# A change to a kernel

A Trainium2 kernel in Tile. Each change is traced through the code before it is run; then its result is given, and at the end why.

## The inputs

From the reference program:

~~~python
D_MODEL = 1024
BATCH = 1
SEQ = 256
DEPTH = 1
CHUNK = 64
Q_BLOCK = 2 * CHUNK
HEAD_DIM = 64
N_FOX_HEADS = 8
N_SB_HEADS = 8
FOX_WIDTH = N_FOX_HEADS * HEAD_DIM
SB_WIDTH = N_SB_HEADS * HEAD_DIM
MIX_WIDTH = FOX_WIDTH + SB_WIDTH
IN_COLS = 3 * FOX_WIDTH + N_FOX_HEADS + 3 * SB_WIDTH
PEER_HEADS = 8
PEER_N_KEYS = 128
PEER_N_EXPERTS = PEER_N_KEYS * PEER_N_KEYS
PEER_TOPK = 16
PEER_D_KEY = 256
PEER_HALF = PEER_D_KEY // 2
PEER_TOKEN_BLOCK = 128
N_MOD = 6
EPS = 1e-6
DEPTH_2 = 2
N_EVEN = (DEPTH_2 + 1) // 2
N_ODD = DEPTH_2 // 2
DIFF_HEADS = 4
DIFF_QK_DIM = 64
DIFF_V_DIM = 2 * DIFF_QK_DIM
ATTN_Q_BLOCK = 128
MOBA_HEADS = 4
MOBA_HEAD_DIM = 128
MOBA_BLOCK = 256
MOBA_TOPK = 3
MOBA_Q_CHUNK = 64
DIFF_QK_W = DIFF_HEADS * 2 * DIFF_QK_DIM
DIFF_V_W = DIFF_HEADS * DIFF_V_DIM
MOBA_W = MOBA_HEADS * MOBA_HEAD_DIM
HY_IN_W = 2 * DIFF_QK_W + DIFF_V_W + 3 * MOBA_W
HY_MIX_W = DIFF_V_W + MOBA_W
GLA_HEADS = 4
GLA_K_W = D_MODEL // 2
GLA_V_W = D_MODEL
GLA_GATE_RANK = 16
def setup_inputs(seed=0):
    out = dict(first_inputs(seed))
    for name, value in second_inputs(seed + 1).items():
        if name != "x":
            out[name + "_2"] = value
    return out
def setup_inputs(seed=0):
    import zlib
    import numpy as np
    out = dict(_drawn_inputs(seed))
    spreads = {}
    factors = {'diff_lambda_2': 4.63, 'diff_subln_2': 8.0, 'gla_b_gate_2': 8.0, 'gla_norm_2': 8.0}
    for name, (base, spread) in spreads.items():
        noise = np.random.default_rng([zlib.crc32(name.encode()), seed]).standard_normal(out[name].shape)
        drawn = base * np.exp(spread * noise) if base else spread * noise
        out[name] = jnp.asarray(drawn.astype(out[name].dtype))
    for name, factor in factors.items():
        out[name] = (out[name] * factor).astype(out[name].dtype)
    return out
~~~

## The kernel

This version passes the check below. Parts that the changes do not touch are left out, as marked.

~~~python
import math
from contextlib import ExitStack
import concourse.bass as bass
from concourse import act_sets
from concourse import mybir
F32 = mybir.dt.float32
F32R = mybir.dt.float32r
BF16 = mybir.dt.bfloat16
U32 = mybir.dt.uint32
U8 = mybir.dt.uint8
AF = mybir.ActivationFunctionType
ALU = mybir.AluOpType
AX = mybir.AxisListType
P = 128
T = 256
D = 1024
KD = 8
NEG = -1e30
ALPHA = 4 ** 0.25
NEX = 7
NEX2 = 4
GQ = 2
PACE = (3, 1)
NW1 = 4
NDG = 6
NATT = 4
HD = 64
LATE = [None, None] + ["wx"] * 4
NBIG = 10
EXP_LN = [s.name for s in act_sets.SETS].index("natural_log_exp_and_others")
_COLS = [("c", 8), ("b_ada", 48), ("g_mix", 8), ("g_ffn", 8), ("g_fox", 1), ("g_sb", 1), ("b_f", 1),
         ("b_gate", 4), ("gla_norm", 2), ("subln", 1), ("mg", 16), ("mb", 16), ("fg", 16), ("fb", 16), ("g_fin", 8)]
_CO = {}
# ... lines 34 to 38 left out
_CC = [("ident", 128), ("foxm", 128), ("sbm", 128), ("negu", 128), ("ones", 128), ("nones", 128),
# ... lines 40 to 43 left out
    _KO[_n] = (_o, _w)
    _o += _w
NCONST = _o
LEVELS = [64, 32, 16, 8, 4, 2, 1, 0]
class Kern:
# ... lines 49 to 55 stand in the diff
        self.n += 1
        return f"{s}_{self.n}"
    def t(self, pool, shape, dt=F32, tag=None, bufs=None):
        return pool.tile(shape, dt, name=self.nm(tag), tag=tag, **({} if bufs is None else {"bufs": bufs}))
    def pa(self):
# ... lines 61 to 68 left out
    def col(self, name, j=0, w=1):
        o, _ = _CO[name]
        return self.cols[:, o + j:o + j + w]
    def cst(self, name):
        o, w = _KO[name]
        return self.const[:, o:o + w]
    def load(self, src):
        raw = self.t(self.pw, [P, 1024], F32, "raw", bufs=4)
        self.loaded = self.nc.sync.dma_start(raw, src)
        return raw
# ... lines 79 to 88 stand in the diff
        else:
# ... lines 90 to 110 stand in the diff
               for k in range(KD)]
        self.last = ins[-1]
        return ins
    def rows(self, acc, W, XT, tb, first, last, halves=(0, 1)):
        mm = self.nc.tensor.matmul
        xh = XT[0][:, tb * P:(tb + 1) * P]
        xl = XT[1][:, tb * P:(tb + 1) * P]
        ops = [(xh, W[0]), (xh, W[1]), (xl, W[0])]
        ins = []
        for i, (x, w) in enumerate(ops):
            for hf in halves:
                ins.append(mm(acc[hf], x, w[:, hf * 512:(hf + 1) * 512], start=first and i == 0, stop=last and i == 2))
        return ins
    def rows_exact(self, acc, W, x, first, last):
        for hf in range(2):
            self.nc.tensor.matmul(acc[hf], x, W[:, hf * 512:(hf + 1) * 512], start=first, stop=last)
    def modulate(self, X, blocks, a, b, back):
        nc = self.nc
        for g in range(0, KD, 4):
            tp = self.pg()
            for j in range(4):
                nc.tensor.transpose(tp[:, j * P:(j + 1) * P], blocks[g + j], self.cst("ident"))
            for j in range(4):
                k, src = g + j, tp[:, j * P:(j + 1) * P]
                if j % 2:
                    nc.vector.tensor_scalar(X[:, k, :], src, a[:, k:k + 1], b[:, k:k + 1], op0=ALU.mult, op1=ALU.add)
                else:
                    nc.scalar.activation(X[:, k, :], src, AF.Identity, scale=a[:, k:k + 1], bias=b[:, k:k + 1])
        for g in range(0, KD, 4):
            tp = self.pg()
            for j in range(4):
                nc.tensor.transpose(tp[:, j * P:(j + 1) * P], X[:, g + j, :], self.cst("ident"))
            nc.scalar.copy(back[:, g * P:(g + 4) * P], tp)
    def accumulate(self, num, stag, W, X, done, early=0, pin=6, prev=lambda n, tb: ()):
        acc = [[self.pacc() for _ in range(2)] for _ in range(2)]
        held, begun = [], []
        for n in range(num):
            x = X(n)
            l = n - (num - stag)
            w = W(n, l if l >= 0 else None)
# ... lines 151 to 154 left out
            self.after(front[0], prev(n, 0))
            begun += front
            if early and n == early - 1:
                self.after(begun[6], self.turned)
            if early - 1 <= n < num - stag:
                for n, w, x in held:
                    self.after(self.rows(acc[1], w, x, 1, n == 0, n == num - 1)[0], prev(n, 1))
                held = []
        self.turned, self.front = [], front[-1]
        if done:
            done(0, acc[0])
        for hf in range(2):
            for j, (n, w, x) in enumerate(held):
                mm = self.rows(acc[1], w, x, 1, n == 0, n == num - 1, (hf,))[0]
                self.after(mm, prev(n, 1))
                if hf and j == pin:
                    self.after(mm, self.turned)
# ... lines 172 to 190 stand in the diff
            for tb in range(2):
                ts = slice(tb * P, (tb + 1) * P)
                for b, W in held:
                    for k in range(2):
                        xh, xl = X[0][:, 2 * b + k, ts], X[1][:, 2 * b + k, ts]
                        begun.append(mm(acc[tb], xh, W[0][:, k, :], start=b + k == 0, stop=False))
                        begun.append(mm(acc[tb], xh, W[1][:, k, :], start=False, stop=False))
                        begun.append(mm(acc[tb], xl, W[0][:, k, :], start=False, stop=b == 3 and k == 1))
            held = []
        self.after(begun[8], self.turned)
        for tb in range(2):
            put(tb, acc[tb])
    def rsqrt(self, v, n, r=None):
# ... lines 204 to 211 left out
        if r is not None:
# ... lines 213 to 215 left out
        nc.vector.scalar_tensor_tensor(out, t, 1.5, z, op0=ALU.add, op1=ALU.mult)
        return out
    def xtiles(self):
        return (self.t(self.px, [P, KD, T], F32R, "xh"), self.t(self.px, [P, KD, T], F32R, "xl"))
    def transpose_split(self, X, blocks, tb, ks, a, b=None):
        nc = self.nc
        hi, lo = X
        ts = slice(tb * P, (tb + 1) * P)
        for g in range(0, len(ks), 4):
            tp = self.pg()
            for j in range(g, min(g + 4, len(ks))):
                self.turned.append(nc.tensor.transpose(tp[:, (j - g) * P:(j - g + 1) * P], blocks[j], self.cst("ident")))
            n = min(4, len(ks) - g)
            f = self.t(self.ps, [P, 4, P], F32, "xf", bufs=2)
            for j in range(n):
                k = ks[g + j]
                src = tp[:, j * P:(j + 1) * P]
# ... lines 233 to 242 left out
            kk = slice(ks[g], ks[g] + st * (n - 1) + 1, st)
# ... lines 244 to 251 left out
    def exp_ln_tables(self, prev):
        nc = self.nc
        load = nc.scalar.add_instruction(mybir.InstLoadActFuncSet(
            name=nc.get_next_instruction_name(), ins=[], outs=[], act_func_set_id=EXP_LN))
        self.after(load, prev)
    def after(self, ins, prev):
        for p in prev:
            self.tc.add_manual_dep(ins.ins, p.ins.name, mybir.DependencyInfo(
                mybir.DependencyClass.NoSync, mybir.DependencyReason.DATA), reason="order")
    def rms_rows(self, x, eps, out):
# ... lines 262 to 266 left out
        nc.vector.tensor_scalar(v, ss, 1.0 / D, eps, op0=ALU.mult, op1=ALU.add)
        r = self.rsqrt(v, 1)
        nc.vector.tensor_scalar(out, x, r, None, op0=ALU.mult)
    def bcast_row(self, src):
        b = self.t(self.pq, [P, D], F32, "bc", bufs=2)
        self.nc.sync.dma_start(b, src.to_broadcast([P, D]))
        return b
    def run(self, upto=99):
        nc, tc = self.nc, self.tc
        PS = bass.MemoryType.PSUM
        with ExitStack() as es:
# ... lines 278 to 284 left out
            self.psg = pool("psg", 2, space=PS)
            self.psc = pool("psc", 4, space=PS)
            self.pd = pool("pd", 1, space=bass.MemoryType.DRAM)
            self.setup()
# ... lines 289 to 295 stand in the diff
                for n, phase in enumerate((self.hybrid, lambda: self.ffn(0), self.gla, lambda: self.ffn(1))):
                    if upto < 3 + n:
                        return
                    with tc.tile_pool(name=f"p{n}", bufs=1) as self.pe:
                        phase()
    def setup(self):
        nc, A = self.nc, self.A
# ... lines 303 to 307 left out
        for tb in range(2):
# ... lines 309 to 314 left out
    def mod_steps(self, j, acc):
        nc = self.nc
        for k, w in enumerate(self.pairs(self.A["w_ada"][j // 5])):
            if k == 0:
                nc.vector.tensor_scalar(acc, w, self.cs[:, k:k + 1], None, op0=ALU.mult)
            else:
                nc.vector.scalar_tensor_tensor(acc, w, self.cs[:, k:k + 1], acc, op0=ALU.mult, op1=ALU.add)
# ... lines 322 to 343 left out
        for k, _ in enumerate(self.mod_steps(j, acc)):
# ... lines 345 to 350 left out
    def first_block(self, es):
        nc, tc, A = self.nc, self.tc, self.A
        mixing = self.tc.tile_pool(name="pe", bufs=1, side="right")
        self.pe = self.ph = mixing.__enter__()
        self.nh = 2
        self.cs = self.t(self.pc, [P, 8], F32, "cs")
        self.cb = self.t(self.po, [P, D], F32, "xt", bufs=2)
        silu = nc.scalar.activation(self.cs, self.col("c", 0, 8), AF.Silu)
        self.exp_ln_tables([silu])
        for hf in range(2):
            ps = self.pacc()
            for r in range(4):
                nc.tensor.matmul(ps[:, r * P:(r + 1) * P], self.cs[:, 4 * hf + r:4 * hf + r + 1].to_broadcast([P, P]),
                                 self.cst("ident"), start=True, stop=True)
            nc.vector.tensor_copy(self.cb[:, hf * 512:(hf + 1) * 512], ps)
        xn = []
        for tb in range(2):
            o = self.t(self.pe, [P, D], F32, "gt") if tb else self.t(self.po, [P, D], F32, "xn")
            self.rms_rows(self.x[tb], 1e-6, o)
            xn.append(o)
        nc.vector.tensor_copy(self.identb, self.cst("ident"))
        nc.vector.tensor_copy(self.foxmb, self.cst("foxm"))
        nc.vector.tensor_copy(self.sbmb, self.cst("sbm"))
        xT = self.t(self.pe, [P, KD, T], F32, "V")
        for tb in range(2):
            for g in range(0, KD, 4):
                tp = self.pacc()
                for j in range(4):
                    nc.tensor.transpose(tp[:, j * P:(j + 1) * P], xn[tb][:, (g + j) * P:(g + j + 1) * P], self.cst("ident"))
                (nc.vector.tensor_copy if g else nc.scalar.copy)(xT[:, g:g + 4, tb * P:(tb + 1) * P],
                                                                 tp.rearrange("p (k t) -> p k t", k=4))
        X = self.xtiles()
        vacc = [[self.pacc() for _ in range(2)] for _ in range(2)]
        quad = [self.pa(), self.pa()]
        sc1 = self.t(self.pe, [P, 8], F32, "sc1")
        nc.vector.tensor_scalar(sc1, self.col("b_ada", 8, 8), 1.0, None, op0=ALU.add)
        ada = [w for k in range(2) for w in self.pairs(A["w_ada_t"][0, k])]
        for k in range(KD):
            mp = self.t(self.ps, [P, 2], F32, "m2", bufs=3)
            if k > 1:
                ada += list(self.pairs(A["w_ada_t"][0, k]))
            for n in range(2):
                self.mod_dot(ada[2 * k + n], mp[:, n:n + 1])
            ab = self.t(self.pe, [P, 2], F32, "ab", bufs=3)
            nc.vector.tensor_tensor(ab[:, 0:1], mp[:, 0:1], self.col("b_ada", k), ALU.add)
            nc.vector.scalar_tensor_tensor(ab[:, 1:2], mp[:, 1:2], sc1[:, k:k + 1], self.col("g_mix", k),
                                           op0=ALU.add, op1=ALU.mult)
            f = self.t(self.po, [P, T], F32, "w1", bufs=NW1)
# ... lines 399 to 402 left out
            if k % 2 == 0:
                qw = [w.rearrange("p (k q n) -> p k q n", k=2, q=4) for w in self.wblock(A["w_in_q"][k // 2])]
            for q in range(4):
# ... lines 406 to 408 left out
                kw = dict(skip_group_check=True)
                mm(out, L[0], xk[0], start=k == 0 and q % 2 == 0, stop=False, **kw)
                mm(out, L[0], xk[1], start=False, stop=False, **kw)
                mm(out, L[1], xk[0], start=False, stop=k == KD - 1, **kw)
            W = self.load(A["w_in_v"][k])
            for tb in range(2):
                self.rows_exact(vacc[tb], W, f[:, tb * P:(tb + 1) * P], k == 0, k == KD - 1)
        def ft(i):
            ps = self.pa()
            self.feat(ps[:, :T], A["w_in_f"][i], X)
            return ps[:, :T]
        def qtile(ps):
            qs = [self.t(self.pe, [P, 2, P], F32, f"q{tb}", bufs=(8 if tb else 3)) for tb in range(2)]
            for tb in range(2):
                for j in range(2):
                    nc.scalar.mul(qs[tb][:, j, :], ps[:, tb * P:(tb + 1) * P], self.cst("qm")[:, j:j + 1])
# ... lines 425 to 445 left out
        V = self.t(self.pe, [P, 2, D], F32, "V")
        for tb in range(2):
            for hf in range(2):
                (nc.vector.tensor_copy if hf else nc.scalar.copy)(V[:, tb, hf * 512:(hf + 1) * 512], vacc[tb][hf])
        V = [V[:, 0], V[:, 1]]
        a2, b2 = (self.t(self.pc, [P, 8], F32, n) for n in ("a2", "b2"))
        gt1 = self.t(self.pe, [P, D], F32, "gt")
        def mods():
            yield from self.mod_affine("g_ffn", a2, b2)
            yield from self.mod_bcast_steps(2, gt1, self.t(self.po, [P, D], F32, "xn"))
        def unit(i, tb, Y, pool, tpool):
# ... lines 457 to 463 left out
            self.mix_norm(i, o[:, :256], S, Y)
            yield
        order = [0, 4, 1, 5, 2, 6, 3, 7]
        def out_proj(tb, Y):
            acc = [self.pacc() for _ in range(2)]
            ws = self.pairs(A["w_out"]) if tb == 0 else (self.load(A["w_out"][n]) for n in range(KD))
            for n, (k, W) in enumerate(zip(order, ws)):
                self.rows_exact(acc, W, Y[:, k, :], n == 0, n == KD - 1)
            x = self.x[tb]
            y = self.t(self.po, [P, D], F32, "xn")
            for hf in range(2):
                sl = slice(hf * 512, (hf + 1) * 512)
                nc.vector.tensor_tensor(y[:, sl], acc[hf], gt1[:, sl], ALU.mult)
                nc.vector.tensor_tensor(x[:, sl], y[:, sl], x[:, sl], ALU.add)
            o = self.t(self.po, [P, D], F32, "xn")
            self.rms_rows(x, 1e-6, o)
            if tb == 0:
                self.X2 = self.t(self.px, [P, 2, KD, P], F32, "xh")
            X2 = self.X2[:, tb]
            self.modulate(X2, self.cut(o), a2, b2, xt[tb])
            return X2
        steps, ahead = mods(), [0, 8, 8, 8]
        Y0 = self.t(self.po, [P, KD, P], F32, "xt", bufs=2)
        for i in range(4):
            if i:
                heads[i, 0] = [qtile(ft(4 * i - 3)), ktile(ft(4 * i - 2))]
                heads[i, 1] = [qtile(ft(4 * i - 1)), ktile(ft(4 * i))]
            else:
                heads[i, 1] = [sq0, ktile(ft(0))]
            for _ in range(ahead[i]):
                next(steps)
            for _ in unit(i, 0, Y0, self.pacc, self.pacc):
                pass
        xt = [self.t(self.po, [P, D], F32, "xt", bufs=2) for _ in range(2)]
        X2 = [out_proj(0, Y0), None]
        self.xt = xt
        qt = {}
        def query(tb, g):
            ps = self.pa()
            blocks = A["w_query"][4 * g:4 * g + 4]
            ws = self.pairs(blocks) if tb == 0 and g else (self.load(blocks[b]) for b in range(4))
            for b in range(4):
                W = next(ws).rearrange("p (k n) -> p k n", k=2)
                for k in range(2):
                    m = nc.tensor.matmul(ps, X2[tb][:, 2 * b + k, :], W[:, k, :], start=b + k == 0, stop=b == 3 and k == 1)
                    if tb == 0 and g and b + k == 0:
                        self.after(m, [self.scores])
            r = self.t(self.po, [P, 4, P], F32, "qr")
            nc.scalar.copy(r, ps.rearrange("p (f n) -> p f n", f=4))
            tp = self.pg()
            for j in range(4):
                nc.tensor.transpose(tp[:, j * P:(j + 1) * P], r[:, j, :], self.cst("ident"))
            q = self.t(self.po, [P, 4, P], F32, "qt", bufs=5)
            nc.scalar.copy(q, tp.rearrange("p (f t) -> p f t", f=4))
            qt[tb, g] = q
        def second():
            Y1 = self.t(self.px, [P, KD, P], F32, "xl")
            for i in range(4):
                yield from unit(i, 1, Y1, self.pa, self.pacc)
            X2[1] = out_proj(1, Y1)
            mixing.__exit__(None, None, None)
            self.ph = es.enter_context(tc.tile_pool(name="ph", bufs=1, side="right", reuse_waits="tile"))
# ... lines 526 to 531 left out
        def done(tb, acc):
            x = self.x[tb]
            y = self.t(self.po, [P, D], F32, "xn")
            for hf in range(2):
                sl = slice(hf * 512, (hf + 1) * 512)
                nc.vector.tensor_tensor(y[:, sl], acc[hf], gt2[:, sl], ALU.mult)
                nc.vector.tensor_tensor(y[:, sl], y[:, sl], x[:, sl], ALU.add)
            self.rms_rows(y, 1e-6, x)
            self.transpose_split(self.X3, self.cut(x), tb, range(KD), lambda k: self.col("g_fin", k))
# ... lines 541 to 543 left out
        rest, routed, acc, self.slot = second(), {}, {}, 0
        self.pex = None
        self.turned = []
        query(0, 0)
        for n in range(2):
            for _ in route(n):
                pass
        gt2 = self.t(self.po, [P, D], F32, "gt2")
        gate = self.mod_bcast_steps(5, gt2, self.t(self.po, [P, D], F32, "ex", bufs=NEX))
        for _ in range(KD - 1):
            next(gate)
        for g in range(1, 4):
            query(0, g)
        next(gate)
        for n in range(16):
            tb, h = divmod(n, 8)
            if h == 0:
                acc[tb] = [self.pacc() for _ in range(2)]
            nxt = route(n + 2) if n < 14 else iter(())
            for step, _ in enumerate(self.experts(tb, *routed.pop(n), acc[tb], h == 0, h == 7)):
                if step % PACE[0] == PACE[1]:
                    next(rest, None)
                next(nxt, None)
            for _ in nxt:
                pass
            if h == 7:
                if tb == 0:
                    self.turned = []
                    self.X3 = self.xtiles()
                else:
                    self.exp_ln_tables([self.dg])
                done(tb, acc[tb])
        self.ring.__exit__(None, None, None)
    def mix_norm(self, i, o, S, Y):
        nc = self.nc
        per = lambda t: t.rearrange("p (h d) -> p h d", h=4)
        m = self.t(self.pe, [P, 256], F32, "mix", bufs=2)
        nc.scalar.activation(m, o, AF.Square)
        ss = self.t(self.ps, [P, 8], F32, "hss")[:, :4]
        nc.vector.tensor_reduce(ss, per(m), AX.X, ALU.add)
        v = self.t(self.ps, [P, 8], F32, "hv")[:, :4]
        nc.vector.scalar_tensor_tensor(v, S, 1e-6, S, op0=ALU.mult, op1=ALU.mult)
        nc.vector.scalar_tensor_tensor(v, ss, 1.0 / HD, v, op0=ALU.mult, op1=ALU.add)
        f = self.rsqrt(v, 4)
        nc.vector.tensor_tensor(per(m), per(o), f.unsqueeze(2).to_broadcast([P, 4, HD]), ALU.mult)
        tp = self.pg()
        for kind in range(2):
            nc.tensor.transpose(tp[:, kind * P:(kind + 1) * P], m[:, kind * P:(kind + 1) * P], self.cst("ident"))
        for kind, gain in enumerate((self.col("g_fox"), self.col("g_sb"))):
            k, src = i + 4 * kind, tp[:, kind * P:(kind + 1) * P]
            nc.scalar.mul(Y[:, k, :], src, gain)
    def pair_av(self, o, c, p, V, c0, tb, first):
        for kb in range(tb + 1):
            ins = self.nc.tensor.matmul(o[:, c:c + HD], p[:, kb * P:(kb + 1) * P], V[kb][:, c0:c0 + HD], start=not first,
                                        stop=kb == tb, skip_group_check=True)
            self.after(ins, first)
            first = first or [ins]
        return first
    def fox_pair(self, i, tb, q, k, V, F2, o, S, pool, tpool, first):
        nc = self.nc
        mm = nc.tensor.matmul
        kw = dict(skip_group_check=True)
        Fq, Fk = F2
        w, ts = (tb + 1) * P, slice(tb * P, (tb + 1) * P)
# ... lines 608 to 621 left out
        tp = tpool()
        for n in range(2 * (tb + 1)):
            nc.tensor.transpose(tp[:, n * P:(n + 1) * P], p[:, n * P:(n + 1) * P], self.cst("ident"))
# ... lines 625 to 628 left out
    def sb_pair(self, i, tb, q, k, V, F2, o, S, pool, tpool, first):
        nc = self.nc
        mm = nc.tensor.matmul
        kw = dict(skip_group_check=True)
# ... lines 633 to 654 left out
    def head_norm(self, o, eps, out, r=None):
        nc = self.nc
        _, a, h, dh = o.shape
        nh = a * h
# ... lines 659 to 683 left out
    def probs_t(self, p, pool=None):
        nc = self.nc
        tp = (pool or self.pg)()
        for i in range(3):
            nc.tensor.transpose(tp[:, i * P:(i + 1) * P], p[:, i * P:(i + 1) * P], self.cst("ident"))
# ... lines 689 to 691 left out
    def av(self, o, pt, V, c0, w, c, step, first):
        mm = self.nc.tensor.matmul
        kw = dict(skip_group_check=True)
# ... lines 695 to 715 left out
    def route(self, h, q, routed, n):
        nc = self.nc
        keys = self.t(self.po, [P, 256], F32, "keys", bufs=2)
        nc.sync.dma_start(keys, self.A["keys"][:, h * 256:(h + 1) * 256])
        ps = self.pg()
        for p in range(2):
            self.scores = nc.tensor.matmul(ps[:, p * P:(p + 1) * P], q[p], keys[:, p * P:(p + 1) * P], start=True, stop=True)
        sc = self.t(self.po, [P, 256], F32, "w1", bufs=NW1)
        nc.scalar.copy(sc, ps[:, 0:256])
        hv = self.t(self.po, [P, 2, 16], F32, "hv2", bufs=2)
        hx = self.t(self.po, [P, 2, 16], U32, "hx", bufs=2)
# ... lines 727 to 730 left out
        cand = self.t(self.po, [P, 16, 16], F32, "w1", bufs=NW1)
        nc.vector.tensor_tensor(cand, hv[:, 0, :].unsqueeze(2).to_broadcast([P, 16, 16]),
                                hv[:, 1, :].unsqueeze(1).to_broadcast([P, 16, 16]), ALU.add)
        tv = self.t(self.po, [P, 16], F32, "tv", bufs=2)
        tp = self.t(self.po, [P, 16], U32, "tp", bufs=2)
        self.top16(cand.rearrange("p a b -> p (a b)"), tv, tp)
        yield
        pos = self.t(self.po, [P, 2, 16], U32, "pos", bufs=2)
        nc.vector.tensor_scalar(pos[:, 0, :], tp, 4, None, op0=ALU.logical_shift_right)
        nc.vector.tensor_scalar(pos[:, 1, :], tp, 15, None, op0=ALU.bitwise_and)
        io = self.cst("iota16")
        I = self.t(self.po, [P, 2, 16], F32, "I", bufs=2)
        for p in range(2):
            m = self.t(self.po, [P, 16, 16], F32, "w1", bufs=NW1)
            nc.vector.tensor_tensor(m, io.unsqueeze(1).to_broadcast([P, 16, 16]),
                                    pos[:, p, :].unsqueeze(2).to_broadcast([P, 16, 16]), ALU.is_equal)
            nc.vector.tensor_tensor(m, m, hx[:, p, :].unsqueeze(1).to_broadcast([P, 16, 16]), ALU.mult)
            nc.vector.tensor_reduce(I[:, p, :], m, AX.X, ALU.add)
            yield
        ids = self.t(self.po, [P, 16], U32, "ids", bufs=4)
        nc.vector.scalar_tensor_tensor(ids, I[:, 0, :], 128.0, I[:, 1, :], op0=ALU.mult, op1=ALU.add)
        gate = self.t(self.po, [P, 16], F32, "gate", bufs=4)
        nm = self.t(self.po, [P, 1], F32, "gneg", bufs=2)
        nc.vector.tensor_scalar(nm, tv[:, 0:1], -1.0, None, op0=ALU.mult)
        s = self.t(self.po, [P, 1], F32, "gsum", bufs=2)
        nc.scalar.activation(gate, tv, AF.Exp, bias=nm, accum_out=s)
        nc.vector.reciprocal(s, s)
        nc.vector.tensor_scalar(gate, gate, s, None, op0=ALU.mult)
        routed[n] = ids, gate
    def experts(self, tb, ids, gate, acc, first, last):
        nc = self.nc
        for j0 in range(0, 16, GQ):
            yield
            d = self.t(self.po, [P, GQ], F32, "d", bufs=4)
            rows = []
            for j in range(GQ):
                self.slot += 1
                own = self.pex is None or self.slot % (NEX + NEX2) < NEX
                r = self.t(self.po if own else self.pex, [P, 2 * D], F32, "ex", bufs=NEX if own else NEX2)
                nc.gpsimd.indirect_dma_start(out=r, out_offset=None, in_=self.A["ex"],
                                             in_offset=bass.IndirectOffsetOnAxis(ap=ids[:, j0 + j:j0 + j + 1], axis=0))
# ... lines 772 to 775 left out
            a = self.t(self.po, [P, GQ], F32, "ga", bufs=4)
            nc.scalar.activation(a, d, AF.Gelu)
            nc.vector.tensor_tensor(a, a, gate[:, j0:j0 + GQ], ALU.mult)
            for j in range(GQ):
                dg = self.t(self.po, [P, P], F32, "dg", bufs=NDG)
                self.dg = nc.scalar.mul(dg, self.cst("ident"), a[:, j:j + 1])
                for hf in range(2):
                    nc.tensor.matmul(acc[hf], dg, rows[j][:, D + hf * 512:D + (hf + 1) * 512],
                                     start=first and j0 + j == 0, stop=last and j0 + j == 15)
    def residual_norm(self, n, l, final=False):
# ... lines 786 to 789 left out
        X = None if final else self.xtiles()
        gc, bc = ("mg", "mb") if n == 0 else ("fg", "fb")
        def done(tb, acc):
# ... lines 793 to 795 left out
            for hf in range(2):
                sl = slice(hf * 512, (hf + 1) * 512)
                nc.vector.scalar_tensor_tensor(y[:, sl], x[:, sl], ALPHA, acc[hf], op0=ALU.mult, op1=ALU.add)
                nc.vector.bn_stats(st[:, hf, :], y[:, sl])
# ... lines 800 to 802 left out
            nc.vector.tensor_scalar(v, mv[:, 1:2], 1e-5, None, op0=ALU.add)
            if final:
                for hf in range(2):
                    sl = slice(hf * 512, (hf + 1) * 512)
                    nc.vector.scalar_tensor_tensor(y[:, sl], y[:, sl], mv[:, 0:1], g[:, sl], op0=ALU.subtract, op1=ALU.mult)
                r = self.rsqrt(v, 1)
                for hf in range(2):
                    sl = slice(hf * 512, (hf + 1) * 512)
                    nc.vector.scalar_tensor_tensor(y[:, sl], y[:, sl], r, b[:, sl], op0=ALU.mult, op1=ALU.add)
                    nc.sync.dma_start(self.A["out"][0, tb * P:(tb + 1) * P, sl], y[:, sl])
                return
            r = self.rsqrt(v, 1)
            nc.vector.tensor_scalar(y, y, mv[:, 0:1], r, op0=ALU.subtract, op1=ALU.mult)
# ... lines 816 to 823 stand in the diff
    def values(self, srcs, X):
        nc = self.nc
        acc = self.token_major(srcs, X, early=3)
        V = []
        for tb in range(2):
            v = self.t(self.pe, [P, D], F32, "V", bufs=2)
            for hf in range(2):
                (nc.vector.tensor_copy if hf else nc.scalar.copy)(v[:, hf * 512:(hf + 1) * 512], acc[tb][hf])
            V.append(v)
        return V
    def rope(self, n, X, tab):
        nc = self.nc
        ps = self.pa()
        for r in range(2):
            self.feat(ps[:, r * T:(r + 1) * T], self.A["hy_f"][n + r], X)
        src = ps.rearrange("p (r t) -> p r t", r=2)
        cs = self.t(self.pe, [P, 2, 2, T], F32, "big", bufs=NBIG)
        for s in range(2):
# ... lines 842 to 849 stand in the diff
        L = pool()
        kw = dict(skip_group_check=True)
        q, k = q[p0:p0 + w], k[p0:p0 + w]
        for r in range(2):
            mm(L[:, 0:128], q[:, r, 0:128], k[:, r, 0:128], start=r == 0, stop=False, **kw)
            mm(L[:, 128:384], q[:, r, 128:256], k[:, r, :], start=False, stop=False, **kw)
        self.masked = self.causal_mask(L)
        return L
    def hybrid(self):
        nc, A = self.nc, self.A
        X = self.X3
# ... lines 861 to 867 stand in the diff
        nc.sync.dma_start(tab.rearrange("p a t -> p (a t)"), A["rope"])
        lm = self.t(self.pe, [P, 4, 64], F32, "lam")
        nc.sync.dma_start(lm.rearrange("p a t -> p (a t)"), A["lam"].to_broadcast([P, 256]))
        pr = self.t(self.pe, [P, 2, 64], F32, "lamp")
# ... lines 872 to 874 left out
        nc.vector.tensor_reduce(ls, pr, AX.X, ALU.add)
        nc.scalar.activation(ls, ls, AF.Exp)
        lam = self.t(self.pe, [P, 1], F32, "lam1")
        nc.vector.scalar_tensor_tensor(lam, ls[:, 0:1], 0.8 - 0.6 * math.exp(0.0), ls[:, 1:2], op0=ALU.add, op1=ALU.subtract)
        td, tm = (tab[:, 0, :], tab[:, 1, :]), (tab[:, 2, :], tab[:, 3, :])
        V = self.values([A["hy_v"][kk] for kk in range(KD)], X)
        Y = [self.t(self.pe, [P, KD, T], F32R, f"y{n}") for n in range(2)]
        sub = self.t(self.pe, [P, 1], F32, "sub8")
        nc.vector.tensor_scalar(sub, self.col("subln"), 1.0 - (0.8 - 0.6 * math.exp(0.0)), None, op0=ALU.mult)
        one = self.cst("ones")[:, 0:1]
        outs, made = [A["hy_out"][k * P:(k + 1) * P, :] for k in range(KD)], {}
        def split(*kk):
            made.update((k, self.wblock(outs[k], tag="wx")) for k in kk)
        for n in range(2):
            if n:
                split(4, 5)
# ... lines 891 to 917 left out
        self.X4, done = self.residual_norm(0, 0)
        turned, masked = self.turned[-1], self.masked
        self.token_major(outs, Y, LATE, done, made=made,
                         prev=lambda n, tb: {'.': [], 'B': [masked], 'D': [av], 'E': [turned], 'F': [self.front] if tb and n > 1 else []}['..BBBB....DEFF..'[8 * tb + n]])
    def diff_head(self, h, q, k, V, lam, od, first):
        nc = self.nc
        ps, rs = [], []
# ... lines 925 to 937 left out
    def ffn(self, l):
        nc, A = self.nc, self.A
        X = self.X4
        NF, STAG = 32, 8
        def up(f):
# ... lines 943 to 948 left out
            hi = self.t(self.pe, [P, T], F32R, "fh", bufs=STAG + 2)
            lo = self.t(self.pe, [P, T], F32R, "fl2", bufs=STAG + 2)
# ... lines 951 to 954 left out
        def put(tb, ps):
# ... lines 956 to 958 left out
            tp = self.pg()
            for j in range(4):
                nc.tensor.transpose(tp[:, j * P:(j + 1) * P], r[:, j, :], self.cst("ident"))
            src = tp.rearrange("p (f t) -> p f t", f=4)
            hi, lo = (t[:, :, tb * P:(tb + 1) * P] for t in h4)
            nc.scalar.copy(hi, src)
            nc.vector.tensor_sub(lo, src, hi.bitcast(F32))
        self.head(A[f"w1h_{l}"], X, put)
        ahead = [(h4[0][:, j, :], h4[1][:, j, :]) for j in range(4)]
        made = [4]
        def h(f):
            if f == 3:
                self.run_late()
            while made[0] < (NF if f >= NF - STAG - 1 else max(f + 2, 6)):
                ahead.append(up(made[0]))
                made[0] += 1
            return ahead[f]
        def W(f, late):
            return self.wblock(A[f"w2_{l}"][f], tag=None if late is None else ("wx", "wy")[late % 2])
        self.X4, done = self.residual_norm(1, l, final=l == 1)
        self.accumulate(NF, STAG, W, h, done, pin=0)
    def gla(self):
        nc, A = self.nc, self.A
        mm = nc.tensor.matmul
        X = self.X4
        keep = lambda: self.t(self.pe, [P, 8, P], F32, "keep", bufs=6)
        temp = lambda: self.t(self.pe, [P, 8, P], F32, "temp", bufs=3)
        flat = lambda t: t.rearrange("p a b -> p (a b)")
# ... lines 987 to 993 stand in the diff
        kx = [keep(), keep()]
        qx = [self.t(self.pe, [P, 8, 64], F32, "qx", bufs=2) for _ in range(2)]
        on = temp()
        nc.gpsimd.memset(on, 1.0)
# ... lines 998 to 1000 left out
        V = self.values([A["gla_v"][kk] for kk in range(KD)], X)
        def ft(n):
            ps = self.pa()
            self.feat(ps[:, :T], A["gla_f"][n], X)
            return ps
        lr = self.t(self.pe, [P, T], F32, "ge", bufs=2)[0:16]
        nc.scalar.copy(lr, ft(0)[0:16, :T])
# ... lines 1008 to 1017 left out
        nc.vector.scalar_tensor_tensor(z, z, 0.0, l, op0=ALU.min, op1=ALU.subtract)
        nc.vector.tensor_tensor_scan(flat(b), flat(on), flat(z), 0.0, ALU.mult, ALU.add)
        for n in range(4):
            nc.scalar.copy(flat(k[:, 2 * n:2 * n + 2, :]), ft(5 + n)[:, :T])
        self.run_late()
        Y = [self.t(self.pe, [P, KD, T], F32R, f"y{n}") for n in range(2)]
        gate = [self.t(self.pq, [P, 4, T], F32, "y", bufs=2) for _ in range(2)]
        def gates(kk, prev=()):
            ps = self.pa()
            self.after(self.feat(ps[:, :T], A["gla_r"][kk], X)[0], prev)
# ... lines 1028 to 1031 left out
            nc.vector.scalar_tensor_tensor(e, ps[:, :T], 0.0, e, op0=ALU.min, op1=ALU.subtract)
            nc.scalar.activation(e, e, AF.Exp)
            nc.vector.scalar_tensor_tensor(gate[kk // 4][:, kk % 4, :], ps[:, :T], self.col("gla_norm", kk % 2), e,
                                           op0=ALU.mult, op1=ALU.mult)
        outs, made = [A["gla_out"][kk * P:(kk + 1) * P, :] for kk in range(KD)], {}
        for n, s in enumerate(LEVELS):
            if s:
                E = temp()
# ... lines 1040 to 1047 stand in the diff
                nc.vector.tensor_tensor(v(K)[:, :, 0, :], v(k)[:, :, 0, :], v(E)[:, :, 0, :], ALU.mult)
            else:
                Q, K = q, k
            for hf in range(2):
                ps = self.pg()
                w = 64 if s else P
                for u in range(4):
                    mm(ps[:, u * w:(u + 1) * w], K[:, 4 * hf + u, :], Q[:, 4 * hf + u, :], start=True, stop=True)
                late = lambda t: t.rearrange("p u (c r s) -> p u c r s", r=2, s=s)[:, :, :, 1, :] if s else t
                src = ps[:, :4 * w].rearrange("p (u t) -> p u t", u=4)
                nc.vector.copy_predicated(late(att[:, 4 * hf:4 * hf + 4, :]),
                                          late(masks[:, n:n + 1, :]).to_broadcast([P, 4] + ([w // s, s] if s else [w])),
                                          src.rearrange("p u (c s) -> p u c s", s=s) if s else src)
# ... lines 1061 to 1072 stand in the diff
        nc.vector.tensor_tensor(e4[:, :, 1, :], e4[:, :, 1, :], q4[:, :, 1, :], ALU.mult)
        ps = self.pacc()
        for h in range(4):
            mm(ps[:, h * P:(h + 1) * P], e4[:, h, 0, :], e4[:, h, 1, :], start=True, stop=True)
        cross = self.t(self.pe, [P, 512], F32, "cross")
        nc.scalar.copy(cross, ps)
        mixed, avs = {}, []
        for pr in range(2):
            for tb in range(2):
                o = self.pacc()
                for hh in range(2):
                    h = 2 * pr + hh
                    sl = o[:, hh * 256:(hh + 1) * 256]
                    vs = slice(h * 256, (h + 1) * 256)
# ... lines 1087 to 1093 left out
        for pr in range(2):
            if pr:
                for kk in range(4, 8):
                    gates(kk, [avs[{6: 3, 7: 3}[kk]]] if kk in {6: 3, 7: 3} else ())
            for tb in range(2):
                m = mixed[pr, tb]
                tp = self.pg()
                ks = slice(4 * pr, 4 * pr + 4)
                ts = slice(tb * P, (tb + 1) * P)
                for j in range(4):
                    nc.tensor.transpose(tp[:, j * P:(j + 1) * P], m[:, j * P:(j + 1) * P], self.cst("ident"))
                f = self.t(self.ps, [P, 4, P], F32, "xf", bufs=2)
                nc.vector.tensor_tensor(f, tp.rearrange("p (k t) -> p k t", k=4), gate[pr][:, :, ts], ALU.mult)
# ... lines 1107 to 1113 stand in the diff
    c = np.zeros((P, NCONST), np.float32)
    def put(name, v):
        o, w = _KO[name]
        c[:, o:o + w] = v
    put("ident", np.eye(P))
    put("foxm", np.where(i[None, :] <= i[:, None], 0.0, NEG))
    put("sbm", np.where(i[:, None] < i[None, :], 0.0, NEG))
    put("negu", np.where(i[:, None] >= i[None, :], -1.0, 0.0))
    put("ones", 1.0)
    put("nones", -1.0)
    put("iota16", np.arange(16, dtype=np.float32)[None, :])
    e8 = np.zeros((P, 8), np.float32)
    e8[:16] = np.tile(np.eye(8), (2, 1))
    put("e8", e8)
# ... lines 1128 to 1131 left out
    put("low", low)
    put("qm", 0.125 * (i[:, None] // 64 == np.arange(2)[None, :]))
    masks = np.zeros((P, len(LEVELS), P), np.float32)
    for n, s in enumerate(LEVELS):
# ... lines 1136 to 1140 left out
        masks[:, n, :] = m
# ... lines 1142 to 1148 left out
def _layout(i):
# ... lines 1150 to 1155 left out
    def feat(w):
        n = w.shape[1] // P
        return np.ascontiguousarray(w.reshape(KD, P, n, P).transpose(2, 1, 0, 3)).reshape(n, P, KD * P)
# ... lines 1159 to 1174 left out
    ada = i["w_ada"][0]
# ... lines 1176 to 1182 left out
    order = []
# ... lines 1184 to 1202 left out
    order = []
# ... lines 1204 to 1243 left out
~~~

## The check

Each version is built for the chip and then run in the instruction-level simulator with its race detector on. The run must end, and the outputs must be finite and agree with the reference within bounds. A version can fail by a data race, a semaphore race, a deadlock, NaN or inf, wrong values, a read of memory that it has not written, or a refusal by the build. The simulator fills memory that was never written with NaN and refuses most reads of bytes that still belong to an earlier tile. Tile gives a tile its slot at its first write; tiles of one tag take their slots in the order in which the code first writes them, while other ready work may be reordered; a deadlock over slots is found when the kernel is built.

## Change 1, to the kernel above

~~~diff
--- before.py
+++ after.py
@@ -49,7 +49,7 @@
     def __init__(self, nc, tc, A):
         self.nc, self.tc, self.A = nc, tc, A
         self.n = 0
-        self.rr, self.share = 0, 1 << 30
+        self.loaded = None
         self.turned = []
         self.late = []
     def nm(self, s):
@@ -79,10 +79,12 @@
     def pairs(self, src):
         for n in range(0, src.shape[0], 2):
             w = self.t(self.po, [P, 2, 1024], F32, "ex", bufs=NEX)
-            self.nc.sync.dma_start(w, src[n:n + 2].rearrange("n p d -> p n d"))
+            ins = self.nc.sync.dma_start(w, src[n:n + 2].rearrange("n p d -> p n d"))
+            if self.loaded:
+                self.after(ins, [self.loaded])
             yield w[:, 0]
             yield w[:, 1]
-    def split(self, raw, lo_eng=None, tag=None, bufs=8):
+    def split(self, raw, tag=None, bufs=8):
         nc = self.nc
         if tag:
             hi, lo = (self.t(self.pq if tag == "wx" else self.pe, [P, 1024], F32R, tag, bufs=bufs) for _ in range(2))
@@ -90,21 +92,18 @@
             hi = self.t(self.ph, [P, 1024], F32R, "wh", bufs=self.nh)
             lo = self.t(self.ph, [P, 1024], F32R, "wl", bufs=self.nh)
         nc.scalar.copy(hi, raw)
-        if lo_eng is None:
-            self.rr += 1
-            lo_eng = nc.gpsimd if self.rr % self.share == 0 else nc.vector
-        lo_eng.tensor_sub(lo, raw, hi.bitcast(F32))
+        nc.vector.tensor_sub(lo, raw, hi.bitcast(F32))
         return hi, lo
-    def wblock(self, src, lo_eng=None, tag=None, bufs=8):
-        return self.split(self.load(src), lo_eng, tag, bufs)
+    def wblock(self, src, tag=None, bufs=8):
+        return self.split(self.load(src), tag, bufs)
     def mm3(self, out, L, R, start, stop):
         mm = self.nc.tensor.matmul
         ins = mm(out, L[0], R[0], start=start, stop=False)
         mm(out, L[0], R[1], start=False, stop=False)
         mm(out, L[1], R[0], start=False, stop=stop)
         return ins
-    def feat(self, out, src, X, lo_eng=None):
-        hi, lo = self.wblock(src, lo_eng)
+    def feat(self, out, src, X):
+        hi, lo = self.wblock(src)
         hv = hi.rearrange("p (k n) -> p k n", k=KD)
         lv = lo.rearrange("p (k n) -> p k n", k=KD)
         ins = [self.mm3(out, (hv[:, k, :], lv[:, k, :]), (X[0][:, k, :], X[1][:, k, :]), k == 0, k == KD - 1)
@@ -172,19 +171,19 @@
         if done:
             done(1, acc[1])
         return acc
-    def token_major(self, srcs, X, tags=(), done=None, order=None, lo_eng=None, made={}, **kw):
+    def token_major(self, srcs, X, tags=(), done=None, order=None, made={}, **kw):
         order = order or list(range(len(srcs)))
         def W(n, l):
             if n in made:
                 return made[n]
-            return self.wblock(srcs[order[n]], lo_eng, None if l is None else tags[l])
+            return self.wblock(srcs[order[n]], None if l is None else tags[l])
         return self.accumulate(len(srcs), len(tags), W, lambda n: (X[0][:, order[n], :], X[1][:, order[n], :]), done, **kw)
-    def head(self, src, X, put, lo_eng=None):
+    def head(self, src, X, put):
         mm = self.nc.tensor.matmul
         acc = [self.pacc() for _ in range(2)]
         held, begun = [], []
         for b in range(4):
-            W = [w.rearrange("p (k n) -> p k n", k=2) for w in self.wblock(src[b], lo_eng)]
+            W = [w.rearrange("p (k n) -> p k n", k=2) for w in self.wblock(src[b])]
             held.append((b, W))
             if b < 2:
                 continue
@@ -289,7 +288,7 @@
             with tc.tile_pool(name="po", bufs=1) as self.po:
                 self.pq = self.po
                 self.first_block(es)
-            self.share, self.nh = 3, 3
+            self.nh = 3
             if upto < 3:
                 return
             with tc.tile_pool(name="pq", bufs=1) as self.pq:
@@ -816,8 +815,8 @@
             self.transpose_split(X, self.cut(y), tb, range(KD), lambda k: self.col(gc, 8 * l + k),
                                  lambda k: self.col(bc, 8 * l + k))
             def affine():
-                nc.gpsimd.tensor_tensor(x, y, g, ALU.mult)
-                nc.gpsimd.tensor_tensor(x, x, b, ALU.add)
+                nc.vector.tensor_tensor(x, y, g, ALU.mult)
+                nc.vector.tensor_tensor(x, x, b, ALU.add)
                 self.tap(("d_xm" if n == 0 else "d_xf") + str(l), lambda o: o[tb * P:(tb + 1) * P, :], x)
             self.late.append(affine)
         return X, done
@@ -842,8 +841,8 @@
             nc.vector.tensor_tensor(cs[:, s], src, tab[s].unsqueeze(1).to_broadcast([P, 2, T]), ALU.mult)
         c, s = cs[:, 0], cs[:, 1]
         o = self.t(self.pe, [P, 2, T], F32, "big", bufs=NBIG)
-        nc.gpsimd.tensor_tensor(o[:, 0, :], c[:, 0, :], s[:, 1, :], ALU.subtract)
-        nc.gpsimd.tensor_tensor(o[:, 1, :], c[:, 1, :], s[:, 0, :], ALU.add)
+        nc.vector.tensor_tensor(o[:, 0, :], c[:, 0, :], s[:, 1, :], ALU.subtract)
+        nc.vector.tensor_tensor(o[:, 1, :], c[:, 1, :], s[:, 0, :], ALU.add)
         return o
     def rope_logits(self, q, k, p0, w, pool):
         mm = self.nc.tensor.matmul
@@ -861,7 +860,7 @@
         gf = self.bcast_row(A["g_final"])
         def scale_x():
             for tb in range(2):
-                nc.gpsimd.tensor_tensor(self.x[tb], self.x[tb], gf, ALU.mult)
+                nc.vector.tensor_tensor(self.x[tb], self.x[tb], gf, ALU.mult)
                 self.tap("d_x2", lambda o: o[tb * P:(tb + 1) * P, :], self.x[tb])
         self.late.append(scale_x)
         tab = self.t(self.pe, [P, 4, T], F32, "big", bufs=NBIG)
@@ -987,7 +986,7 @@
         masks = self.t(self.pe, [P, 8, P], U8, "masks")
         mf = temp()
         nc.sync.dma_start(flat(mf), A["masks"])
-        nc.gpsimd.tensor_copy(masks, mf)
+        nc.vector.tensor_copy(masks, mf)
         gup = self.t(self.pe, [16, 512], F32, "gup")
         nc.sync.dma_start(gup, A["gla_up"])
         b, q, k, att = keep(), keep(), keep(), keep()
@@ -1040,8 +1039,8 @@
                 v = lambda t: flat(t).rearrange("p (c r s) -> p c r s", r=2, s=s)
                 nb = 1024 // (2 * s)
                 mid = v(b)[:, :, 0, s - 1:s].to_broadcast([P, nb, s])
-                nc.gpsimd.tensor_tensor(v(E)[:, :, 0, :], mid, v(b)[:, :, 0, :], ALU.subtract)
-                nc.gpsimd.tensor_tensor(v(E)[:, :, 1, :], v(b)[:, :, 1, :], mid, ALU.subtract)
+                nc.vector.tensor_tensor(v(E)[:, :, 0, :], mid, v(b)[:, :, 0, :], ALU.subtract)
+                nc.vector.tensor_tensor(v(E)[:, :, 1, :], v(b)[:, :, 1, :], mid, ALU.subtract)
                 nc.scalar.activation(E, E, AF.Exp, scale=1.0 / 16.0)
                 Q, K = qx[n % 2], kx[n % 2]
                 nc.vector.tensor_tensor(flat(Q).rearrange("p (c s) -> p c s", s=s), v(q)[:, :, 1, :], v(E)[:, :, 1, :], ALU.mult)
@@ -1061,12 +1060,12 @@
             if n % 2:
                 gates(n // 2)
             for kk in {6: (4, 5), 7: (6, 7)}.get(n, ()):
-                made[kk] = self.wblock(outs[kk], None if kk % 2 else nc.gpsimd, "wx")
+                made[kk] = self.wblock(outs[kk], None, "wx")
         E = temp()
         b4 = b.rearrange("p (h r) t -> p h r t", r=2)
         e4 = E.rearrange("p (h r) t -> p h r t", r=2)
-        nc.gpsimd.tensor_tensor(e4[:, :, 0, :], b4[:, :, 0, P - 1:P].to_broadcast([P, 4, P]), b4[:, :, 0, :], ALU.subtract)
-        nc.gpsimd.tensor_copy(e4[:, :, 1, :], b4[:, :, 1, :])
+        nc.vector.tensor_tensor(e4[:, :, 0, :], b4[:, :, 0, P - 1:P].to_broadcast([P, 4, P]), b4[:, :, 0, :], ALU.subtract)
+        nc.vector.tensor_copy(e4[:, :, 1, :], b4[:, :, 1, :])
         nc.scalar.activation(E, E, AF.Exp, scale=1.0 / 16.0)
         q4, k4 = (t.rearrange("p (h r) t -> p h r t", r=2) for t in (q, k))
         nc.vector.tensor_tensor(e4[:, :, 0, :], e4[:, :, 0, :], k4[:, :, 0, :], ALU.mult)
@@ -1107,7 +1106,7 @@
                 nc.scalar.copy(Y[0][:, ks, ts], f)
                 nc.vector.tensor_sub(Y[1][:, ks, ts], f, Y[0][:, ks, ts].bitcast(F32))
         self.X4, done = self.residual_norm(0, 1)
-        self.token_major(outs, Y, LATE, done, lo_eng=nc.gpsimd, made=made)
+        self.token_major(outs, Y, LATE, done, made=made)
 def _constants():
     import numpy as np
     i = np.arange(P)
~~~

### Trace

1. The diff, hunk by hunk.
 - `__init__`: drops `self.rr, self.share`, adds `self.loaded = None`.
 - `pairs`: keeps the DMA into tag "ex" and adds a NoSync edge from it to `self.loaded`.
 - `split`, `wblock`, `feat`: lose `lo_eng`. The low half always goes to VectorE. Tags touched: "wh"/"wl" in `self.ph`, "wx" in `self.pq`, "wy" in `self.pe`.
 - `token_major`, `head`: lose `lo_eng`; their `wblock` calls are shortened.
 - `run`: `self.share, self.nh = 3, 3` becomes `self.nh = 3`.
 - `affine`, `rope`, `scale_x`: SBUF operations move from gpsimd to vector.
 - `gla`: the `masks` copy, the E differences and the E copy move to vector; the preparation of `made[kk]` becomes `self.wblock(outs[kk], None, "wx")`; the last `token_major` call loses `lo_eng`.

2. Names. Does any printed line still read `self.rr` or `self.share`? The only printed reader was in `split`, and it is removed; the only other writer was in `run`, also removed. `self.loaded` is set to None first and reassigned in `load` by `self.loaded = self.nc.sync.dma_start(raw, src)`, and `pairs` guards with `if self.loaded:`. The names are consistent in the printed code.

3. The new edge in `pairs`. Can it make a cycle? Its target is always a load already traced, on the same sync queue, and the edge says only "not before". Trip 1 of `out_proj(0)`: the "ex" DMA is placed behind the last raw load. That load can wait for a "raw" slot, four of them, whose readers were traced earlier still. Every such edge points backwards in trace order, so an order that follows the trace satisfies it wherever the trace itself is feasible. The edge is NoSync and carries no data; the semaphores on "ex" remain Tile's. Nothing found here.

4. Engine legality of the moved operations. `affine`, `scale_x` and `rope` have fp32 SBUF inputs and an SBUF output. The `masks` copy is fp32 to U8 in SBUF; VectorE computes in fp32 and casts on a copy, and the values come from a mask array. The E differences use broadcast views of `b`, all starting at partition 0, so the Trainium skill's page on VectorE, which names two SBUF inputs in different quadrants as a hang hazard, is not touched. Dependencies between engines are Tile's own. These moves stand.

5. Call sites against the new signature `wblock(self, src, tag=None, bufs=8)`.
 - `self.wblock(A["w_in_q"][k // 2])`: tag None, as before.
 - `self.wblock(src[b])` in `head`: tag None.
 - `self.wblock(outs[k], tag="wx")` in `hybrid`: keyword, right.
 - `self.wblock(A[f"w2_{l}"][f], tag=...)` in `ffn`: keyword, right.
 - `token_major`: `self.wblock(srcs[order[n]], None if l is None else tags[l])`: the second place is now `tag`, right.
 - `gla`: `self.wblock(outs[kk], None, "wx")`. The second place is `tag`, so tag is None, and the third is `bufs`, so bufs is "wx".

 The last does not match. Does the string in `bufs` raise an error? `split(raw, None, "wx")` tests `if tag:`, which is false, and the `else` branch writes `self.t(self.ph, [P, 1024], F32R, "wh", bufs=self.nh)` and the same for "wl". `bufs` is never read there. No refusal comes from the string; the tiles silently land in the "wh"/"wl" rings instead of "wx".

6. Slots of "wh" in `gla`. `self.nh` is 3 by the line in `run`, so there are three "wh" and three "wl" slots. The loop over LEVELS has n = 0..7, with `{6: (4, 5), 7: (6, 7)}`.
 - n = 1, 3, 5: `gates(n // 2)` calls `feat`, takes one "wh" tile, and its matmuls release it.
 - n = 6: made[4] and made[5] each take one "wh" and one "wl". Two of three slots are now held.
 - n = 7: `gates(3)` takes the third slot; its matmuls release it. Then made[6] takes it: three of three held by made[4], made[5], made[6].
 - n = 7, second block: made[7] needs a fourth slot.

 What frees one? The readers of made[4] are the `rows` calls inside the last `token_major(outs, Y, LATE, done, made=made)`, where `W(n, l)` returns `made[n]` at n = 4 for tb 0, and `held` keeps it for tb 1 until the second loop.

7. Can those matmuls run before made[7] has its slot? The "wh" order after made[7] is: `gates(4)`..`gates(7)` in the `pr` loop, then `token_major` n = 0 and 1 (l = -2, -1, tag None) and n = 2 and 3 (l = 0, 1, `LATE[0]`, `LATE[1]` = None). All take "wh" tiles behind made[7], since tiles of one tag are first written in code order.
 - made[4]'s tb 0 matmul accumulates in acc[0], which n = 0 opens with `start=first and i == 0`. It has to follow the n = 0 matmuls, which read a "wh" tile behind made[7].
 - It also reads `XT[0]` from Y[:, 4, :], which is written from `gate[pr]` with pr = 1, made by `gates(4)` and later, again "wh" tiles behind made[7].

 The chain is: made[7] waits for the release of made[4] (or 5 or 6, which read the same accumulators even later). That release waits for n = 0 and for `gates(4)`. Those wait for "wh" slots after made[7]. The cycle is closed, with no alternative order.

8. Could a different slot free up? Every other earlier "wh" tile is already consumed; the pool holds three only, and four tiles are held at once by the code. Four blocks with three slots fail even before the later gates are counted. Under the old call the tag was "wx" with 8 slots, hi and lo sharing it, which is exactly four blocks; that room is now bypassed. The hybrid path, using `tag="wx"` by keyword, does not show the fault.

9. Remaining places. `accumulate` at n = 6, 7 takes made entries too; no further "wx" tile is requested in `gla`, so "wx" itself is idle there. `head` and `ffn` are unaffected. The lines between 1087 and 1093 are left out, but none of them could release made[4], as its matmuls are issued by `token_major`.

10. Weighing. The step 5 mismatch leads to the slot cycle of steps 6 and 7, independent of timing and met while the build schedules the kernel, so before any simulated value. No fault was found in the moved vector operations or in the `pairs` edge. The forecast is a deadlock over the "wh"/"wl" slots in `gla`, at made[7].

Verdict before the run: it deadlocks (chance of passing: 3 in 100).

### Result

The version deadlocked.

~~~text
DeadlockException: Deadlock detected!
Tile bc_2753_10573 (needed by I-10574, InstDMACopy from kernel.py::271) is waiting for a slot of tag 'bc' of pool 'pq' (bufs=2); all of that tag's slots are held by bc_2691_10257, bc_2692_10259.
Tile wh_2630_9976 (needed by I-9978, InstTensorCopy from kernel.py::94) is waiting for a slot of tag 'wh' of pool 'ph' (bufs=3); all of that tag's slots are held by wh_2614_9908, wh_2617_9914, wh_2627_9970.
Tile raw_2683_10202 (needed by I-10203, InstDMACopy from kernel.py::77) is waiting for a slot of tag 'raw' of pool 'pw' (bufs=4); all of that tag's slots are held by raw_2629_9974, raw_2668_10088, raw_2673_10126, raw_2678_10164.
If the tiles on a line above must be live at the same time, raise bufs= for their tag or give some of them another tag.
  line 1239, in kernel: with _tile.TileContext(nc, schedule_with_timeline_sim=True) as tc:
~~~

## Trying a fix

Steps 5 to 7 found this fault. The message's wh_2630_9976 is the fourth prepared block of `gla`; the three tiles that hold tag 'wh' (bufs=3), wh_2614_9908, wh_2617_9914 and wh_2627_9970, are the first three. The 'raw' and 'bc' lines are likely followers. The repair must put "wx" back in the place of `tag`.

~~~diff
--- before.py
+++ after.py
@@ -1061,5 +1061,5 @@
                 gates(n // 2)
             for kk in {6: (4, 5), 7: (6, 7)}.get(n, ()):
-                made[kk] = self.wblock(outs[kk], None, "wx")
+                made[kk] = self.wblock(outs[kk], tag="wx")
         E = temp()
         b4 = b.rearrange("p (h r) t -> p h r t", r=2)
~~~

With the keyword, the four prepared blocks take eight tiles of tag "wx" with bufs=8, four high and four low, so none of them holds a "wh" or "wl" slot and `gates` finds those free. This is the placement of the version before the change. The remaining risk is a second fault hidden by the deadlock: the moved vector operations or the new edge in `pairs` could still close a cycle, though the trace found none, and the build got past the earlier phases. Chance of passing: 90 in 100.

The patched version passed the check.

The run confirms that the four prepared blocks fit once "wx" reaches `tag`, and that no second fault in the check lay behind the deadlock; the patched version was not run on a chip. The patch cures the fault and gives up nothing: the VectorE moves and the `pairs` edge stay, though neither was tested alone. The 'raw' and 'bc' waits needed no repair of their own: with only this line changed, the build had no deadlock. No other printed `wblock` call needs mending.

## Why change 1 failed

A positional argument binds by place, so removing a parameter from the middle of a signature shifts every later one. Before the change the second place of `wblock` was `lo_eng` and the third was `tag`, so "wx" gave the prepared blocks slots of their own.

The deciding rule, that tiles of one tag are first written in code order, comes from the check's description. Under it, no later "wh" tile can go ahead of the one that waits.

On a chip. The build stops while the instructions are being ordered, so no program exists and nothing reaches a chip.

The trace in hindsight. The forecast was right. Step 5 decided it by binding `(outs[kk], None, "wx")` to the new parameters; steps 6 and 7 supplied the count and the cycle. Step 7's order of the tb 0 matmuls leans partly on left-out lines in `accumulate`, and step 9 on left-out lines in `gla`. The trace did not predict the 'raw' and 'bc' waits, which the message adds. The patched version passed with the vector moves and the `pairs` edge in place, which agrees with steps 3 and 4.

To carry over. When a parameter is removed from the middle of a signature, bind every positional call to the new order, and check whether a shifted tag silently moves long-lived tiles into a ring with fewer slots than are held at once.
